# Transformer block: chunked attention, multiscale pooling, gated merge and SwiGLU

A Trainium2 kernel in Tile, and a series of changes to it. Each change is traced through the code, then its result is given.

The kernel streams every weight matrix except `pool_w` as units of up to four 128-row blocks by 256 columns: `nc.sync` loads `raw`, ScalarE rounds it to `hi`, VectorE writes the remainder to `lo`, and TensorE adds three products per block in `panel` or `panel_v`. Most activations stay feature-major, in 2 KiB tiles from the 64-slot `slots` pool and the 16-slot `mid` pool, split into high and low parts in the same way. Attention heads, pooling, the second norm and `finish_tile` are generators that `step()` advances once after each half of a unit, while `later` holds deferred VectorE work for the next step. Tile orders engines through tile dependencies and slot releases, and PSUM is divided into three `d` banks for panels and five `a` banks for all other TensorE work.

## The reference

~~~python
import math
import jax, jax.numpy as jnp
from jax import lax
import numpy as np
D_MODEL = 2048
BATCH = 1
SEQ = 512
DEPTH = 1
CHUNK = 64
LEFT_CHUNKS = 8
BAND = LEFT_CHUNKS + 1
N_HEADS = 16
HEAD_DIM = 64
ATTN_WIDTH = N_HEADS * HEAD_DIM
MAX_REL = 128
POOL_WINDOWS = (2, 4, 8, 16)
N_POOL_GROUPS = len(POOL_WINDOWS)
POOL_WIDTH = D_MODEL // 2
POOL_GROUP = POOL_WIDTH // N_POOL_GROUPS
IN_WIDTH = 3 * ATTN_WIDTH + POOL_WIDTH + 2 * D_MODEL
D_FF = ((8 * D_MODEL + 3 * 256 - 1) // (3 * 256)) * 256
EPS = 1e-6
NEG_INF = -1e30
kernel_name = "hybrid_chunk_attn_pool_gated_block"
def rms_norm(x, g):
    xf = x.astype(jnp.float32)
    y = xf * lax.rsqrt(jnp.mean(xf * xf, axis=-1, keepdims=True) + EPS)
    return (y * g.astype(jnp.float32)).astype(x.dtype)
def chunked_rel_attention(q, k, v, rel_bias):
    B, S, _ = q.shape
    nc = S // CHUNK
    qc = q.reshape(B, nc, CHUNK, N_HEADS, HEAD_DIM)
    pad = ((0, 0), (LEFT_CHUNKS * CHUNK, 0), (0, 0))
    kp = jnp.pad(k, pad).reshape(B, nc + LEFT_CHUNKS, CHUNK, N_HEADS, HEAD_DIM)
    vp = jnp.pad(v, pad).reshape(B, nc + LEFT_CHUNKS, CHUNK, N_HEADS, HEAD_DIM)
    band_idx = jnp.arange(nc)[:, None] + jnp.arange(BAND)[None, :]
    kb = kp[:, band_idx].reshape(B, nc, BAND * CHUNK, N_HEADS, HEAD_DIM)
    vb = vp[:, band_idx].reshape(B, nc, BAND * CHUNK, N_HEADS, HEAD_DIM)
    scale = 1.0 / math.sqrt(HEAD_DIM)
    s = jnp.einsum('bnihd,bnjhd->bhnij', qc, kb).astype(jnp.float32) * scale
    i = jnp.arange(CHUNK)
    j = jnp.arange(BAND * CHUNK)
    dist = LEFT_CHUNKS * CHUNK + i[:, None] - j[None, :]
    rel_idx = jnp.clip(dist, -MAX_REL, MAX_REL) + MAX_REL
    bias = rel_bias.astype(jnp.float32)[:, rel_idx]
    key_pos = (jnp.arange(nc)[:, None] - LEFT_CHUNKS) * CHUNK + j[None, :]
    valid = key_pos >= 0
    s = s + bias[None, :, None]
    s = jnp.where(valid[None, None, :, None, :], s, NEG_INF)
    p = jax.nn.softmax(s, axis=-1).astype(v.dtype)
    o = jnp.einsum('bhnij,bnjhd->bnihd', p, vb)
    return o.reshape(B, S, ATTN_WIDTH)
def multiscale_pool(u, pool_w, pool_scale):
    B, S, _ = u.shape
    uf = u.astype(jnp.float32)
    cs = jnp.concatenate([jnp.zeros((B, 1, POOL_WIDTH), jnp.float32),
                          jnp.cumsum(uf, axis=1)], axis=1)
    t = jnp.arange(S)
    outs = []
    for g, w in enumerate(POOL_WINDOWS):
        sl = slice(g * POOL_GROUP, (g + 1) * POOL_GROUP)
        lo = jnp.maximum(t + 1 - w, 0)
        cnt = (t + 1 - lo).astype(jnp.float32)[None, :, None]
        mean = (cs[:, 1:, sl] - cs[:, lo, sl]) / cnt
        outs.append(mean - uf[..., sl])
    d = jnp.stack(outs, axis=2).astype(u.dtype)
    y = jnp.einsum('bsgc,gce->bsge', d, pool_w).reshape(B, S, POOL_WIDTH)
    return y * pool_scale
def swiglu(h, w_gate_up, w_down):
    gu = h @ w_gate_up
    gate, up = gu[..., :D_FF], gu[..., D_FF:]
    return (jax.nn.silu(gate) * up) @ w_down
def setup_inputs(seed: int = 0) -> dict:
    key = jax.random.key(seed)
    ks = jax.random.split(key, 16)
    f32 = jnp.float32
    def nrm(k, shape, fan_in):
        return jax.random.normal(k, shape, f32) * (fan_in ** -0.5)
    def gain(k, shape):
        return 1.0 + 0.02 * jax.random.normal(k, shape, f32)
    return {
        "x": jax.random.normal(ks[0], (BATCH, SEQ, D_MODEL), f32),
        "norm_mix": gain(ks[1], (DEPTH, D_MODEL)),
        "w_in": nrm(ks[2], (DEPTH, D_MODEL, IN_WIDTH), D_MODEL),
        "rel_bias": 0.1 * jax.random.normal(ks[3], (DEPTH, N_HEADS, 2 * MAX_REL + 1), f32),
        "pool_w": nrm(ks[4], (DEPTH, N_POOL_GROUPS, POOL_GROUP, POOL_GROUP), POOL_GROUP),
        "pool_scale": gain(ks[5], (DEPTH, POOL_WIDTH)),
        "w_branch_a": nrm(ks[6], (DEPTH, ATTN_WIDTH, D_MODEL), ATTN_WIDTH),
        "w_branch_b": nrm(ks[7], (DEPTH, POOL_WIDTH, D_MODEL), POOL_WIDTH),
        "w_out": nrm(ks[8], (DEPTH, D_MODEL, D_MODEL), D_MODEL),
        "norm_ffn": gain(ks[9], (DEPTH, D_MODEL)),
        "w_gate_up": nrm(ks[10], (DEPTH, D_MODEL, 2 * D_FF), D_MODEL),
        "w_down": nrm(ks[11], (DEPTH, D_FF, D_MODEL), D_FF),
        "norm_final": gain(ks[12], (D_MODEL,)),
    }
def reference(x, norm_mix, w_in, rel_bias, pool_w, pool_scale, w_branch_a, w_branch_b,
              w_out, norm_ffn, w_gate_up, w_down, norm_final):
    a0 = 3 * ATTN_WIDTH
    a1 = a0 + POOL_WIDTH
    a2 = a1 + D_MODEL
    for l in range(DEPTH):
        h = rms_norm(x, norm_mix[l])
        z = h @ w_in[l]
        q = z[..., :ATTN_WIDTH]
        k = z[..., ATTN_WIDTH:2 * ATTN_WIDTH]
        v = z[..., 2 * ATTN_WIDTH:a0]
        u = z[..., a0:a1]
        gate_a = jax.nn.sigmoid(z[..., a1:a2])
        gate_b = jax.nn.sigmoid(z[..., a2:])
        y_a = chunked_rel_attention(q, k, v, rel_bias[l])
        y_b = multiscale_pool(u, pool_w[l], pool_scale[l])
        merged = gate_a * (y_a @ w_branch_a[l]) + gate_b * (y_b @ w_branch_b[l])
        x = x + merged @ w_out[l]
        x = x + swiglu(rms_norm(x, norm_ffn[l]), w_gate_up[l], w_down[l])
    return rms_norm(x, norm_final)
_drawn_inputs = setup_inputs
def setup_inputs(seed=0):
    import zlib
    import numpy as np
    out = dict(_drawn_inputs(seed))
    spreads = {}
    factors = {'norm_mix': 5.199,
     'rel_bias': 8.0,
     'pool_scale': 5.705,
     'norm_ffn': 14.193,
     'norm_final': 8.448}
    for name, (base, spread) in spreads.items():
        noise = np.random.default_rng([zlib.crc32(name.encode()), seed]).standard_normal(out[name].shape)
        drawn = base * np.exp(spread * noise) if base else spread * noise
        out[name] = __import__('jax').numpy.asarray(drawn.astype(out[name].dtype))
    for name, factor in factors.items():
        out[name] = (out[name] * factor).astype(out[name].dtype)
    return out
~~~

## The kernel

This version passes the check below.

~~~python
import math
from collections import deque
from contextlib import ExitStack
import concourse.bass as bass
import concourse.tile as tile
from concourse import mybir
from concourse._compat import with_exitstack
from concourse.masks import make_identity
F32 = mybir.dt.float32
F32R = mybir.dt.float32r
AF = mybir.ActivationFunctionType
ALU = mybir.AluOpType
AX = mybir.AxisListType
P = 128
EPS = 1e-6
NEG_INF = -1e30
MAX_REL = 128
WINDOWS = (2, 4, 8, 16)
N_SLOTS = 64
N_SLOTS_B = 16
FF_BLOCKS = (12, 12, 10, 10)
KU = 4
CU = 256
AHEAD = 4
@with_exitstack
def hybrid_block_kernel(
    ctx: ExitStack,
    tc: tile.TileContext,
    x: bass.AP,
    norm_mix: bass.AP,
    w_in: bass.AP,
    rel_bias: bass.AP,
    pool_w: bass.AP,
    pool_scale: bass.AP,
    w_branch_a: bass.AP,
    w_branch_b: bass.AP,
    w_out: bass.AP,
    norm_ffn: bass.AP,
    w_gate_up: bass.AP,
    w_down: bass.AP,
    norm_final: bass.AP,
    out: bass.AP,
):
    nc = tc.nc
    _, S, D = x.shape
    NT = S // P
    KD = D // P
    H = rel_bias.shape[1]
    AW = w_branch_a.shape[1]
    DH = AW // H
    KA = AW // P
    PWID = w_branch_b.shape[1]
    KB = PWID // P
    F = w_down.shape[1]
    KF = F // P
    assert S == 512 and DH == 64 and sum(FF_BLOCKS) == KF
    x = x[0]
    w_in, w_out, w_gate_up, w_down = w_in[0], w_out[0], w_gate_up[0], w_down[0]
    w_branch_a, w_branch_b, pool_w = w_branch_a[0], w_branch_b[0], pool_w[0]
    out = out[0]
    const = ctx.enter_context(tc.tile_pool(name="const", bufs=1))
    stage = ctx.enter_context(tc.tile_pool(name="stage", bufs=1))
    slots = ctx.enter_context(tc.tile_pool(name="slots", bufs=N_SLOTS))
    psum = ctx.enter_context(tc.tile_pool(name="psum", bufs=1, space=bass.MemoryType.PSUM))
    ctx.enter_context(tc.manual_schedule())
    serial = [0]
    def slot(dt=F32, name="t", pool=None):
        serial[0] += 1
        if pool is not None:
            return pool.tile([P, 512], dt, tag="b", name=f"{name}_{serial[0]}")
        return slots.tile([P, 512], dt, tag="t", name=f"{name}_{serial[0]}")
    def bank(kind):
        serial[0] += 1
        return psum.tile([P, 512], F32, tag=kind, name=f"ps{kind}_{serial[0]}", bufs=3 if kind == "d" else 5)
    mm = nc.tensor.matmul
    units = []
    def rows(w, r0, nk, c0, ncol):
        return w[r0:r0 + nk * P, c0:c0 + ncol].rearrange("(k p) c -> p k c", p=P)
    def add_panel(w, nk, c0, r0=0, cuts=None):
        k = 0
        for n in cuts or [KU] * (nk // KU):
            units.append((rows(w, r0 + k * P, n, c0, CU), n))
            k += n
        assert k == nk
    state = {"load": 0, "hi": 0, "lo": 0, "use": 0}
    raw_t, hi_t, lo_t = {}, {}, {}
    def load_to(n):
        while state["load"] < min(n, len(units)):
            i = state["load"]
            ap, nk = units[i]
            raw_t[i] = stage.tile([P, KU, CU], F32, tag="raw", name=f"raw{i}", bufs=AHEAD)
            nc.sync.dma_start(raw_t[i][:, :nk], ap)
            state["load"] += 1
    def hi_to(n):
        while state["hi"] < min(n, len(units)):
            i = state["hi"]
            nk = units[i][1]
            load_to(i + 1)
            hi_t[i] = stage.tile([P, KU, CU], F32R, tag="hi", name=f"hi{i}", bufs=3)
            nc.scalar.activation(hi_t[i][:, :nk], raw_t[i][:, :nk], AF.Copy)
            state["hi"] += 1
    def lo_to(n):
        while state["lo"] < min(n, len(units)):
            i = state["lo"]
            nk = units[i][1]
            hi_to(i + 1)
            lo_t[i] = stage.tile([P, KU, CU], F32R, tag="lo", name=f"lo{i}", bufs=2)
            nc.vector.tensor_tensor(lo_t[i][:, :nk], raw_t[i][:, :nk], hi_t[i][:, :nk].bitcast(F32),
                                    op=ALU.subtract)
            del raw_t[i]
            state["lo"] += 1
    def next_unit():
        i = state["use"]
        state["use"] += 1
        lo_to(i + 1)
        load_to(i + AHEAD)
        return hi_t.pop(i), lo_t.pop(i), units[i][1], i
    active, waiting, later = [], deque(), []
    since = [99]
    spacing = [6]
    def step():
        now, later[:] = list(later), []
        for fn in now:
            fn()
        since[0] += 1
        if waiting and since[0] >= spacing[0]:
            active.append(waiting.popleft())
            since[0] = 0
        for g in list(active):
            if next(g, "end") == "end":
                active.remove(g)
    def drain():
        while active or waiting or later:
            step()
    def product(ps, wh, wl, ah, al, start, stop):
        mm(ps, wh, al, start=start, stop=False)
        mm(ps, wh, ah, start=False, stop=False)
        mm(ps, wl, ah, start=False, stop=stop)
    def panel(nk, ah, al, evac, before=None):
        banks = [bank("d"), bank("d")]
        k0 = 0
        while k0 < nk:
            hi, lo, n, i = next_unit()
            for oc in range(2):
                for k in range(n):
                    kk = k0 + k
                    c = slice(oc * P, (oc + 1) * P)
                    product(banks[oc], hi[:, k, c], lo[:, k, c], ah[kk], al[kk], kk == 0, kk == nk - 1)
                if k0 + n == nk:
                    evac(oc, banks[oc])
                if oc == 0:
                    hi_to(i + 2)
                    if before is not None:
                        before(k0 // KU + 1)
                else:
                    lo_to(i + 2)
                step()
            k0 += n
    def split(src, name, scale=None, pool=None):
        h = slot(F32R, name + "h", pool)
        l = slot(F32R, name + "l", pool)
        if scale is None:
            nc.scalar.activation(h, src, AF.Copy)
            later.append(lambda: nc.vector.tensor_tensor(l, src, h.bitcast(F32), op=ALU.subtract))
        else:
            nc.scalar.activation(h, src, AF.Copy, scale=scale)
            later.append(lambda: nc.vector.scalar_tensor_tensor(
                l, src, scale, h.bitcast(F32), op0=ALU.mult, op1=ALU.subtract))
        return h, l
    def newton(y, a, t):
        nc.vector.tensor_tensor(t, y, y, op=ALU.mult)
        nc.vector.tensor_tensor(t, t, a, op=ALU.mult)
        nc.vector.tensor_scalar(t, t, -0.5, 1.5, op0=ALU.mult, op1=ALU.add)
        nc.vector.tensor_tensor(y, y, t, op=ALU.mult)
    NB = AW // CU
    for i in range(NB):
        for part in range(3):
            add_panel(w_in, KD, part * AW + i * CU)
    for i in range(PWID // CU):
        add_panel(w_in, KD, 3 * AW + i * CU)
    for i in range(D // CU):
        add_panel(w_branch_a, KA, i * CU)
    for i in range(D // CU):
        add_panel(w_in, KD, 3 * AW + PWID + i * CU)
        add_panel(w_in, KD, 3 * AW + PWID + D + i * CU)
        add_panel(w_branch_b, KB, i * CU)
    for i in range(D // CU):
        add_panel(w_out, KD, i * CU)
    def cuts_of(n):
        cuts = []
        while n:
            m = KU if n > 2 * KU or n == KU or n == 2 * KU else min(KU, (n + 1) // 2)
            cuts.append(m)
            n -= m
        return cuts
    ff_order = []
    starts = [sum(FF_BLOCKS[:b]) for b in range(len(FF_BLOCKS))]
    for b, n in enumerate(FF_BLOCKS):
        for f in range(0, n, 2):
            if b == 0 or f > 0:
                ff_order.append(("gu", b, f))
        if b + 1 < len(FF_BLOCKS):
            ff_order.append(("gu", b + 1, 0))
        ff_order.append(("down", b, 0))
    for what, b, f in ff_order:
        if what == "gu":
            c = (starts[b] + f) * P
            add_panel(w_gate_up, KD, c)
            add_panel(w_gate_up, KD, F + c)
        else:
            for i in range(D // CU):
                add_panel(w_down, FF_BLOCKS[b], i * CU, starts[b] * P, cuts_of(FF_BLOCKS[b]))
    xpool = ExitStack()
    xn_pool = xpool.enter_context(tc.tile_pool(name="xn", bufs=1, reuse_waits="tile"))
    xn = [xn_pool.tile([P, NT, 512], F32, name=f"xn{c}") for c in range(D // 512)]
    for c in range(D // 512):
        nc.scalar.dma_start(xn[c], x[:, c * 512:(c + 1) * 512].rearrange("(t p) f -> p t f", p=P))
        if c == 0:
            load_to(1)
            grow = const.tile([2 * KD + KB, P], F32, name="grow")
            nc.scalar.dma_start(grow[0:KD], norm_mix.rearrange("o (k p) -> (o k) p", p=P))
            nc.scalar.dma_start(grow[KD:2 * KD], norm_ffn.rearrange("o (k p) -> (o k) p", p=P))
            nc.scalar.dma_start(grow[2 * KD:], pool_scale.rearrange("o (k p) -> (o k) p", p=P))
    load_to(AHEAD)
    BW = 640
    rb_sb = const.tile([H, BW], F32, name="rb_sb")
    nc.scalar.dma_start(rb_sb[:, 0:2 * MAX_REL + 1], rel_bias[0])
    ident = const.tile([P, P], F32, name="ident")
    make_identity(nc, ident)
    ones = const.tile([P, P], F32, name="ones")
    nc.gpsimd.memset(ones, 1.0)
    onesr = const.tile([P, P], F32R, name="onesr")
    nc.vector.tensor_copy(onesr, ones)
    gains = const.tile([P, 2 * KD + KB], F32, name="gains")
    g_ps = bank("a")
    nc.tensor.transpose(g_ps[:, :2 * KD + KB], grow, ident[:2 * KD + KB, :2 * KD + KB])
    nc.vector.tensor_copy(gains, g_ps[:, :2 * KD + KB])
    xt_dram = tc.dram_tile([KD, P, 512], F32, name="xt_dram")
    XH, XL = [None] * KD, [None] * KD
    def transpose_chunk(c):
        for j in range(4):
            k = 4 * c + j
            ps = bank("a")
            for t in range(NT):
                nc.tensor.transpose(ps[:, t * P:(t + 1) * P], xn[c][:, t, j * P:(j + 1) * P], ident)
            XH[k] = slot(F32R, "xh")
            XL[k] = slot(F32R, "xl")
            g = gains[:, k:k + 1]
            nc.scalar.activation(XH[k], ps, AF.Copy, scale=g)
            nc.vector.scalar_tensor_tensor(XL[k], ps, g, XH[k].bitcast(F32), op0=ALU.mult, op1=ALU.subtract)
            xt = slot(F32, "xt")
            nc.scalar.activation(xt, ps, AF.Copy)
            nc.sync.dma_start(xt_dram[k], xt)
    ssq = const.tile([P, NT, D // 512], F32, name="ssq")
    junk = const.tile([P, 512], F32, name="junk")
    rstd = const.tile([P, NT], F32, name="rstd")
    r_bc = const.tile([P, 512], F32, name="r_bc")
    small = const.tile([P, 2, NT], F32, name="small")
    def squares(c):
        for t in range(NT):
            nc.vector.tensor_tensor_reduce(out=junk, in0=xn[c][:, t], in1=xn[c][:, t], scale=1.0, scalar=0.0,
                                           op0=ALU.mult, op1=ALU.add, accum_out=ssq[:, t, c:c + 1])
    def row_rstd(ss):
        nc.vector.tensor_reduce(small[:, 0], ss, axis=AX.X, op=ALU.add)
        nc.vector.tensor_scalar(small[:, 0], small[:, 0], 1.0 / D, EPS, op0=ALU.mult, op1=ALU.add)
        nc.scalar.activation(rstd, small[:, 0], AF.Sqrt)
        nc.vector.reciprocal(rstd, rstd)
        newton(rstd, small[:, 0], small[:, 1])
    def first_norm():
        for c in range(D // 512):
            squares(c)
            yield
        row_rstd(ssq)
        yield
        ps = bank("a")
        for t in range(NT):
            nc.tensor.transpose(ps[:, t * P:(t + 1) * P], rstd[:, t:t + 1].to_broadcast([P, P]), ident)
        nc.vector.tensor_copy(r_bc, ps)
    rb_dram = tc.dram_tile([H, BW], F32, name="rb_dram")
    last = 2 * MAX_REL
    nc.vector.tensor_copy(rb_sb[:, last + 1:], rb_sb[:, last:last + 1].to_broadcast([H, BW - last - 1]))
    nc.scalar.dma_start(rb_dram, rb_sb)
    Q, K, KL, VS, YA = {}, {}, {}, {}, {}
    LOHALF, HIHALF = slice(0, DH), slice(DH, 2 * DH)
    def evac_q(pair, ps):
        tmp = slot(F32, "qf")
        nc.vector.scalar_tensor_tensor(tmp, ps, 1.0 / math.sqrt(DH), r_bc, op0=ALU.mult, op1=ALU.mult)
        qa, qb = slot(F32R, "qa"), slot(F32R, "qb")
        nc.scalar.activation(qa[LOHALF], tmp[LOHALF], AF.Copy)
        nc.scalar.activation(qb[HIHALF], tmp[HIHALF], AF.Copy)
        def rest():
            nc.vector.tensor_tensor(qa[HIHALF], tmp[LOHALF], qa.bitcast(F32)[LOHALF], op=ALU.subtract)
            nc.vector.tensor_tensor(qb[LOHALF], tmp[HIHALF], qb.bitcast(F32)[HIHALF], op=ALU.subtract)
        later.append(rest)
        Q[2 * pair], Q[2 * pair + 1] = qa, qb
    def evac_k(pair, ps):
        tmp = slot(F32, "kf")
        nc.vector.tensor_tensor(tmp, ps, r_bc, op=ALU.mult)
        ka, kb, kl = slot(F32R, "ka"), slot(F32R, "kb"), slot(F32R, "kl")
        nc.scalar.activation(ka[LOHALF], tmp[LOHALF], AF.Copy)
        nc.scalar.activation(kb[HIHALF], tmp[HIHALF], AF.Copy)
        nc.scalar.activation(ka[HIHALF], tmp[LOHALF], AF.Copy)
        nc.scalar.activation(kb[LOHALF], tmp[HIHALF], AF.Copy)
        def rest():
            nc.vector.tensor_tensor(kl[LOHALF], tmp[LOHALF], ka.bitcast(F32)[LOHALF], op=ALU.subtract)
            nc.vector.tensor_tensor(kl[HIHALF], tmp[HIHALF], kb.bitcast(F32)[HIHALF], op=ALU.subtract)
        later.append(rest)
        K[2 * pair], K[2 * pair + 1] = ka, kb
        KL[pair] = kl
    def panel_v(i, pool):
        banks = [bank("d"), bank("d")]
        k0 = 0
        while k0 < KD:
            hi, lo, n, u = next_unit()
            for b in range(2):
                for k in range(n):
                    kk = k0 + k
                    for t in (2 * b, 2 * b + 1):
                        o = banks[b][:, (t % 2) * CU:(t % 2 + 1) * CU]
                        tok = slice(t * P, (t + 1) * P)
                        first = kk == 0 and t % 2 == 0
                        final = kk == KD - 1
                        mm(o, XH[kk][:, tok], hi[:, k], start=first, stop=False, skip_group_check=True)
                        mm(o, XH[kk][:, tok], lo[:, k], start=False, stop=False, skip_group_check=True)
                        mm(o, XL[kk][:, tok], hi[:, k], start=False, stop=final, skip_group_check=True)
                if k0 + n == KD:
                    for t in (2 * b, 2 * b + 1):
                        evac_v(i, t, banks[b][:, (t % 2) * CU:(t % 2 + 1) * CU], pool)
                if b == 0:
                    hi_to(u + 2)
                else:
                    lo_to(u + 2)
                step()
            k0 += n
    def evac_v(i, t, ps, pool):
        vs = slot(F32R, "vs", pool)
        v4 = vs.rearrange("p (h s d) -> p h s d", s=2, d=DH)
        p3 = ps.rearrange("p (h d) -> p h d", d=DH)
        r = rstd[:, t:t + 1]
        nc.scalar.activation(v4[:, :, 0], p3, AF.Copy, scale=r)
        later.append(lambda: nc.vector.scalar_tensor_tensor(
            v4[:, :, 1], p3, r, v4.bitcast(F32)[:, :, 0], op0=ALU.mult, op1=ALU.subtract))
        VS[i, t] = vs
    S_AT = {3: (0, 0), 2: (1, 0), 0: (1, 384), 1: (2, 0)}
    T_AT = {0: (0, 0), 1: (1, 0), 3: (1, 384), 2: (2, 0)}
    T_LEN = (512, 512, 256)
    def attention(h):
        i, pair, odd = h // (CU // DH), h // 2, h % 2
        hh = h % (CU // DH)
        hi_half = HIHALF if odd else LOHALF
        q, k, kl = Q.pop(h), K.pop(h), KL[pair]
        bias = slot(F32, "bias")
        nc.sync.dma_start(bias, bass.AP(tensor=rb_dram.tensor, offset=rb_dram.offset + h * BW + 1,
                                        ap=[[1, P], [1, 512]]))
        nc.gpsimd.memset(bias[0:64, 0:64], NEG_INF)
        stat = slots.tile([P, 4, NT], F32, tag="stat", name=f"stat{h}", bufs=3)
        mx, neg, den, inv = (stat[:, n] for n in range(4))
        ps = {}
        def scores(t):
            b, c = S_AT[t]
            if c == 0:
                ps[b] = bank("a")
            n = (t + 1) * P
            o = ps[b][:, c:c + n]
            tok = slice(t * P, (t + 1) * P)
            mm(o, q[:, tok], k[:, :n], start=True, stop=False)
            mm(o, q[hi_half, tok], kl[hi_half, :n], start=False, stop=True)
        sc = {}
        def biased(t):
            b, c = S_AT[t]
            if c == 0:
                sc[b] = slot(F32, "sc")
            n = (t + 1) * P
            nc.vector.tensor_tensor_reduce(out=sc[b][:, c:c + n], in0=ps[b][:, c:c + n],
                                           in1=bias[:, 0:n][:, ::-1], scale=1.0, scalar=-3.0e38,
                                           op0=ALU.add, op1=ALU.max, accum_out=mx[:, t:t + 1])
        scores(3)
        scores(2)
        yield
        scores(0)
        scores(1)
        biased(3)
        biased(2)
        yield
        biased(0)
        biased(1)
        nc.vector.tensor_scalar(neg, mx, -1.0, None, op0=ALU.mult)
        yield
        for t in (3, 2, 0, 1):
            b, c = S_AT[t]
            e = sc[b][:, c:c + (t + 1) * P]
            nc.scalar.activation(e, e, AF.Exp, bias=neg[:, t:t + 1], accum_out=den[:, t:t + 1])
        yield
        nc.vector.reciprocal(inv, den)
        for t in (3, 2, 0, 1):
            b, c = S_AT[t]
            e = sc[b][:, c:c + (t + 1) * P]
            nc.vector.tensor_scalar(e, e, inv[:, t:t + 1], None, op0=ALU.mult)
        yield
        tp, ph, pl = {}, {}, {}
        def turn(kt):
            b, c = T_AT[kt]
            if c == 0:
                tp[b] = bank("a")
            for t in range(kt, NT):
                sb, sc0 = S_AT[t]
                o = c + (t - kt) * P
                nc.tensor.transpose(tp[b][:, o:o + P], sc[sb][:, sc0 + kt * P:sc0 + (kt + 1) * P], ident)
        def parts_h(b):
            n = T_LEN[b]
            ph[b] = slot(F32R, "ph")
            nc.scalar.activation(ph[b][:, :n], tp[b][:, :n], AF.Copy)
        def parts_l(b):
            n = T_LEN[b]
            pl[b] = slot(F32R, "pl")
            nc.vector.tensor_tensor(pl[b][:, :n], tp[b][:, :n], ph[b].bitcast(F32)[:, :n], op=ALU.subtract)
        turn(0)
        yield
        parts_h(0)
        turn(1)
        turn(3)
        yield
        parts_l(0)
        parts_h(1)
        turn(2)
        yield
        parts_l(1)
        parts_h(2)
        yield
        parts_l(2)
        o_ps = bank("a")
        n_mm = 2 * NT
        done = 0
        for kt in (0, 1, 2, 3):
            b, c = T_AT[kt]
            n = 512 - kt * P
            for part in (ph, pl):
                mm(o_ps[:, kt * P:], VS[i, kt][:, hh * 2 * DH:(hh + 1) * 2 * DH], part[b][:, c:c + n],
                   start=done == 0, stop=done == n_mm - 1)
                done += 1
        yield
        low = slot(F32, "ol")
        nc.scalar.activation(low[LOHALF], o_ps[HIHALF], AF.Copy)
        yield
        if not odd:
            YA[pair] = slot(F32, "ya")
        nc.vector.tensor_tensor(YA[pair][hi_half], o_ps[LOHALF], low[LOHALF], op=ALU.add)
    def start_hook(u):
        if u < 4:
            transpose_chunk(u)
    midpool = ctx.enter_context(ExitStack())
    mid = None
    transpose_chunk(0)
    hi_to(1)
    norm_gen = first_norm()
    next(norm_gen)
    for i in range(NB):
        if i == 0:
            banks0 = []
            def evac0(oc, ps):
                banks0.append(ps)
                if oc == 1:
                    for _ in norm_gen:
                        pass
                    evac_q(0, banks0[0])
                    evac_q(1, banks0[1])
            def hook0(u):
                start_hook(u)
                next(norm_gen, None)
            panel(KD, XH, XL, evac0, hook0)
            xpool.close()
            mid = midpool.enter_context(tc.tile_pool(name="mid", bufs=N_SLOTS_B, reuse_waits="tile"))
        else:
            panel(KD, XH, XL, lambda oc, ps, i=i: evac_q(2 * i + oc, ps))
        panel(KD, XH, XL, lambda oc, ps, i=i: evac_k(2 * i + oc, ps))
        panel_v(i, mid)
        for h in range(CU // DH):
            waiting.append(attention(i * (CU // DH) + h))
    U = {}
    def evac_u(m, ps):
        U[m] = slot(F32, "u", mid)
        nc.vector.tensor_tensor(U[m], ps, r_bc, op=ALU.mult)
    YAH, YAL = {}, {}
    for i in range(PWID // CU):
        panel(KD, XH, XL, lambda oc, ps, i=i: evac_u(2 * i + oc, ps))
    drain()
    for j in range(KA):
        YAH[j], YAL[j] = split(YA[j], "ya")
    step()
    A = {}
    def evac_a(m, ps):
        A[m] = slot(F32, "a")
        nc.scalar.activation(A[m], ps, AF.Copy)
    for i in range(D // CU):
        panel(KA, YAH, YAL, lambda oc, ps, i=i: evac_a(2 * i + oc, ps))
    inv_cnt = const.tile([P, len(WINDOWS), 16], F32, name="inv_cnt")
    for g, w in enumerate(WINDOWS):
        for t in range(w):
            nc.gpsimd.memset(inv_cnt[:, g, t:t + 1], 1.0 / (t + 1))
    YBH, YBL = {}, {}
    def pooling(g):
        w = WINDOWS[g]
        pw = slot(F32, "pw")
        nc.sync.dma_start(pw.rearrange("p (k e) -> p k e", k=2), pool_w[g].rearrange("(k p) e -> p k e", p=P))
        pwh, pwl = split(pw, "pw")
        yield
        dh, dl = [], []
        for j in range(2):
            u = U.pop(2 * g + j)
            prev, sh = u, 1
            while sh < w:
                s = slot(F32, "s")
                nc.vector.tensor_tensor(s[:, sh:], prev[:, sh:], prev[:, :512 - sh], op=ALU.add)
                nc.vector.tensor_copy(s[:, :sh], prev[:, :sh])
                prev, sh = s, sh * 2
                yield
            d = slot(F32, "d")
            nc.vector.scalar_tensor_tensor(d[:, w:], prev[:, w:], 1.0 / w, u[:, w:], op0=ALU.mult, op1=ALU.subtract)
            nc.vector.tensor_tensor(d[:, :w], prev[:, :w], inv_cnt[:, g, :w], op=ALU.mult)
            nc.vector.tensor_tensor(d[:, :w], d[:, :w], u[:, :w], op=ALU.subtract)
            a, b = split(d, "d")
            dh.append(a)
            dl.append(b)
            yield
        yield
        for e in range(2):
            ps = bank("a")
            for k in range(2):
                c = slice(k * 256 + e * P, k * 256 + (e + 1) * P)
                product(ps, pwh[:, c], pwl[:, c], dh[k], dl[k], k == 0, k == 1)
            m = 2 * g + e
            yield
            YBH[m], YBL[m] = split(ps, "yb", gains[:, 2 * KD + m:2 * KD + m + 1], mid)
            yield
    spacing[0] = 0
    waiting.append((y for g in range(len(WINDOWS)) for y in pooling(g)))
    SG = {}
    def evac_gate(which, m, ps):
        s = slot(F32, "sg")
        nc.vector.tensor_tensor(s, ps, r_bc, op=ALU.mult)
        nc.scalar.activation(s, s, AF.Sigmoid)
        if which == 0:
            later.append(lambda: nc.vector.tensor_tensor(A[m], A[m], s, op=ALU.mult))
        else:
            SG[m] = s
    def evac_b(m, ps):
        s = SG.pop(m)
        nc.vector.tensor_tensor(s, ps, s, op=ALU.mult)
        nc.vector.tensor_tensor(A[m], A[m], s, op=ALU.add)
    MH, ML = {}, {}
    n_blk = D // CU
    for i in range(n_blk):
        panel(KD, XH, XL, lambda oc, ps, i=i: evac_gate(0, 2 * i + oc, ps))
        panel(KD, XH, XL, lambda oc, ps, i=i: evac_gate(1, 2 * i + oc, ps))
        if i == 0:
            drain()
        if i == n_blk - 1:
            XH = XL = None
            for m in range(2 * i):
                MH[m], ML[m] = split(A.pop(m), "m")
        panel(KB, YBH, YBL, lambda oc, ps, i=i: evac_b(2 * i + oc, ps))
    for m in range(2 * n_blk - 2, 2 * n_blk):
        MH[m], ML[m] = split(A.pop(m), "m")
    step()
    X1, HH, HL = {}, {}, {}
    acc = [None]
    def evac_o(m, ps):
        xt = slot(F32, "xt", mid)
        nc.sync.dma_start(xt, xt_dram[m])
        X1[m] = xt
        nc.vector.tensor_tensor(xt, ps, xt, op=ALU.add)
        sq = slot(F32, "sq")
        nc.scalar.activation(sq, xt, AF.Square)
        g = gains[:, KD + m:KD + m + 1]
        def rest():
            if acc[0] is None:
                acc[0] = sq
            else:
                nc.vector.tensor_tensor(acc[0], acc[0], sq, op=ALU.add)
        later.append(rest)
        HH[m], HL[m] = split(xt, "h2", g)
    for i in range(n_blk):
        panel(KD, MH, ML, lambda oc, ps, i=i: evac_o(2 * i + oc, ps))
    MH = ML = None
    r2 = const.tile([P, 512], F32, name="r2")
    def second_norm():
        yield
        yield
        ah, al = split(acc[0], "acc")
        yield
        ps = bank("a")
        mm(ps, onesr, al, start=True, stop=False)
        mm(ps, onesr, ah, start=False, stop=True)
        yield
        var, tmp = slot(F32, "var"), slot(F32, "tmp")
        nc.vector.tensor_scalar(var, ps, 1.0 / D, EPS, op0=ALU.mult, op1=ALU.add)
        nc.scalar.activation(r2, var, AF.Sqrt)
        yield
        nc.vector.reciprocal(r2, r2)
        newton(r2, var, tmp)
    waiting.append(second_norm())
    DHH, DHL, SIL = {}, {}, {}
    def evac_g(f, ps):
        s = slot(F32, "sil")
        nc.vector.tensor_tensor(s, ps, r2, op=ALU.mult)
        nc.scalar.activation(s, s, AF.Silu)
        SIL[f] = s
    def evac_up(f, ps):
        s = SIL.pop(f)
        t = slot(F32, "up")
        nc.vector.tensor_tensor(t, ps, r2, op=ALU.mult)
        nc.vector.tensor_tensor(t, t, s, op=ALU.mult)
        DHH[f], DHL[f] = split(t, "hid")
    ssq2 = const.tile([P, NT, KD], F32, name="ssq2")
    Y, GF = [], []
    def finish_tile(m):
        x2 = X1.pop(m)
        yield
        ps = bank("a")
        for t in range(NT):
            nc.tensor.transpose(ps[:, t * P:(t + 1) * P], x2[:, t * P:(t + 1) * P], ident)
        yield
        for t in range(NT):
            nc.scalar.activation(junk[:, :P], ps[:, t * P:(t + 1) * P], AF.Square, accum_out=ssq2[:, t, m:m + 1])
        for t in range(NT):
            c = slice((m % 4) * P, (m % 4 + 1) * P)
            nc.vector.tensor_tensor(Y[m // 4][t][:, c], ps[:, t * P:(t + 1) * P], GF[m // 4][:, c], op=ALU.mult)
    def evac_d(m, ps, final):
        nc.vector.tensor_tensor(X1[m], ps, X1[m], op=ALU.add)
        if final:
            active.append(finish_tile(m))
    for what, b, f in ff_order:
        if what == "gu":
            f0 = starts[b] + f
            panel(KD, HH, HL, lambda oc, ps, f0=f0: evac_g(f0 + oc, ps))
            panel(KD, HH, HL, lambda oc, ps, f0=f0: evac_up(f0 + oc, ps))
            continue
        final = b == len(FF_BLOCKS) - 1
        if final:
            HH = HL = None
            for c in range(D // 512):
                Y.append([slot(F32, "y") for t in range(NT)])
                g = slot(F32, "gf")
                nc.sync.dma_start(g, bass.AP(tensor=norm_final.tensor, offset=norm_final.offset + c * 512,
                                             ap=[[0, P], [1, 512]]))
                GF.append(g)
        fs = range(starts[b], starts[b] + FF_BLOCKS[b])
        ah, al = [DHH.pop(f) for f in fs], [DHL.pop(f) for f in fs]
        for i in range(n_blk):
            panel(len(ah), ah, al, lambda oc, ps, i=i, final=final: evac_d(2 * i + oc, ps, final))
    drain()
    row_rstd(ssq2)
    for t in range(NT):
        for c in range(D // 512):
            y = Y[c][t]
            if c % 2 == 0:
                nc.vector.tensor_scalar(y, y, rstd[:, t:t + 1], None, op0=ALU.mult)
                nc.sync.dma_start(out[t * P:(t + 1) * P, c * 512:(c + 1) * 512], y)
            else:
                nc.scalar.activation(y, y, AF.Copy, scale=rstd[:, t:t + 1])
                nc.scalar.dma_start(out[t * P:(t + 1) * P, c * 512:(c + 1) * 512], y)
_INS = ["x", "norm_mix", "w_in", "rel_bias", "pool_w", "pool_scale", "w_branch_a", "w_branch_b",
        "w_out", "norm_ffn", "w_gate_up", "w_down", "norm_final"]
_OUT = (1, 512, 2048)
def kernel(**inputs):
    import numpy as np
    import concourse.bacc as bacc
    from concourse.bass_utils import run_bass_kernel_spmd
    nc = bacc.Bacc("TRN2", target_bir_lowering=False, num_devices=1)
    arrays, args = {}, []
    for name in _INS:
        a = np.ascontiguousarray(inputs[name])
        arrays[f"in_{name}"] = a
        args.append(nc.dram_tensor(f"in_{name}", a.shape, mybir.dt.from_np(a.dtype), kind="ExternalInput").ap())
    args.append(nc.dram_tensor("out_0", _OUT, F32, kind="ExternalOutput").ap())
    with tile.TileContext(nc) as tc:
        hybrid_block_kernel(tc, *args)
    r = run_bass_kernel_spmd(nc, [arrays], core_ids=[0])
    return r.results[0]["out_0"]
~~~

## The check

Each version is built for the chip and then run in the instruction-level simulator with its race detector on. The run must end, and the outputs must be finite and agree with the reference within bounds. A version can fail by a data race (a PSUM bank conflict among them), a semaphore race, a deadlock, NaN or inf, wrong values, a read of memory that it has not written, or a refusal by the build. The simulator fills memory that was never written with NaN and refuses most reads of bytes that still belong to an earlier tile. Tile gives a tile its slot at its first write; tiles of one tag take their slots in the order in which the code first writes them, while other ready work may be reordered; a deadlock over slots is found when the kernel is built.

## Change 1, to the kernel above

~~~diff
--- before.py
+++ after.py
@@ -21,7 +21,8 @@
 FF_BLOCKS = (12, 12, 10, 10)
 KU = 4
 CU = 256
-AHEAD = 4
+AHEAD = 3
+SPLIT = 3
 @with_exitstack
 def hybrid_block_kernel(
     ctx: ExitStack,
@@ -96,7 +97,7 @@
             i = state["hi"]
             nk = units[i][1]
             load_to(i + 1)
-            hi_t[i] = stage.tile([P, KU, CU], F32R, tag="hi", name=f"hi{i}", bufs=3)
+            hi_t[i] = stage.tile([P, KU, CU], F32R, tag="hi", name=f"hi{i}", bufs=SPLIT)
             nc.scalar.activation(hi_t[i][:, :nk], raw_t[i][:, :nk], AF.Copy)
             state["hi"] += 1
     def lo_to(n):
@@ -104,7 +105,7 @@
             i = state["lo"]
             nk = units[i][1]
             hi_to(i + 1)
-            lo_t[i] = stage.tile([P, KU, CU], F32R, tag="lo", name=f"lo{i}", bufs=2)
+            lo_t[i] = stage.tile([P, KU, CU], F32R, tag="lo", name=f"lo{i}", bufs=SPLIT)
             nc.vector.tensor_tensor(lo_t[i][:, :nk], raw_t[i][:, :nk], hi_t[i][:, :nk].bitcast(F32),
                                     op=ALU.subtract)
             del raw_t[i]
@@ -112,8 +113,8 @@
     def next_unit():
         i = state["use"]
         state["use"] += 1
-        lo_to(i + 1)
-        load_to(i + AHEAD)
+        lo_to(i + SPLIT)
+        load_to(i + SPLIT + AHEAD)
         return hi_t.pop(i), lo_t.pop(i), units[i][1], i
     active, waiting, later = [], deque(), []
     since = [99]
@@ -148,12 +149,8 @@
                     product(banks[oc], hi[:, k, c], lo[:, k, c], ah[kk], al[kk], kk == 0, kk == nk - 1)
                 if k0 + n == nk:
                     evac(oc, banks[oc])
-                if oc == 0:
-                    hi_to(i + 2)
-                    if before is not None:
-                        before(k0 // KU + 1)
-                else:
-                    lo_to(i + 2)
+                if oc == 0 and before is not None:
+                    before(k0 // KU + 1)
                 step()
             k0 += n
     def split(src, name, scale=None, pool=None):
@@ -326,10 +323,6 @@
                 if k0 + n == KD:
                     for t in (2 * b, 2 * b + 1):
                         evac_v(i, t, banks[b][:, (t % 2) * CU:(t % 2 + 1) * CU], pool)
-                if b == 0:
-                    hi_to(u + 2)
-                else:
-                    lo_to(u + 2)
                 step()
             k0 += n
     def evac_v(i, t, ps, pool):
~~~

The change splits weights three units ahead inside `next_unit`, removes the look-ahead calls from `panel` and `panel_v`, and sets three buffers each for `raw`, `hi` and `lo`. Two things are to be checked: whether the `hi` and `lo` slots that unit i+2 takes belong to a unit whose matmuls are already issued, and whether `load_to(i + SPLIT + AHEAD)` only reuses `raw` slots whose `lo` subtraction comes earlier.

In `next_unit` for unit i, `lo_to(i + SPLIT)` writes `hi` and `lo` through unit i+2. Each tag has three buffers, so unit i+2 takes the slots of unit i-1. Those are read by unit i-1's subtraction and by its matmuls in `panel` or `panel_v`. Both loops call `next_unit` again only after both halves of the previous unit are written, so every reader stands before the new writer.

`load_to(i + SPLIT + AHEAD)` reaches unit i+5. With three `raw` buffers, units i+3 to i+5 take the slots of units i to i+2. The last reader of each is its subtraction in `lo_to`, written by the line above or earlier. The `load_to(i + 1)` inside `hi_to` finds its unit already loaded.

The removed calls reached only unit i+1, which `next_unit` has split already. `stage` holds 3 + 3 + 3 buffers of 4 KiB where it held 4 + 3 + 2, so the space left for `xn` is the same. Every wait for a `raw`, `hi` or `lo` slot points backwards in the code.

Verdict: it passes the check.

Result: the version passed the check.

## Change 2, to the kernel above

~~~diff
--- before.py
+++ after.py
@@ -530,7 +530,7 @@
                 product(ps, pwh[:, c], pwl[:, c], dh[k], dl[k], k == 0, k == 1)
             m = 2 * g + e
             yield
-            YBH[m], YBL[m] = split(ps, "yb", gains[:, 2 * KD + m:2 * KD + m + 1], mid)
+            YBH[m], YBL[m] = split(ps, "yb", gains[:, 2 * KD + m:2 * KD + m + 1])
             yield
     spacing[0] = 0
     waiting.append((y for g in range(len(WINDOWS)) for y in pooling(g)))
~~~

The change allocates the `YBH` and `YBL` tiles from the default `slots` pool instead of the `mid` pool. Two things are to be checked: whether the 64 slots of tag `t` hold `XH`, `XL`, `A`, `YBH`, `YBL` and the gate and pooling temporaries live together, and whether `mid` still hands its 16 slots from `VS` and `U` to `X1` only after their last readers.

At i = 0 the two gate panels make 16 steps, which carry `pooling(0)` and part of `pooling(1)`; `drain()` runs the rest. Tag `t` then holds `XH` 16, `XL` 16, `A` 16 and two `SG` tiles, 50 in all. Each finished group now adds four `YBH` and `YBL` tiles, whose last readers are in `panel(KB, YBH, YBL, ...)` after `drain()`. Two groups make 58.

Group 2 adds `pwh` and `pwl` (60) and the first `dh` and `dl` (62). For j = 1, `d` and its `dh` fill slots 63 and 64. The deferred subtraction must then give the second `dl` a 65th. `d` is freed only by that same subtraction. `dh`, `pwh`, `pwl` and the first pair wait for `product`, which reads this `dl`. `YBH`, `YBL`, `XH`, `XL`, `A` and `SG` have readers after `drain()`. No slot can come free, and the circle is closed.

`mid` is not the obstacle: `evac_o` first writes `X1` after the first two `drain()` calls, behind the last readers of `VS` and `U`.

Verdict: it deadlocks.

Result: the version deadlocked.

~~~text
DeadlockException: Deadlock detected!
Tile dl_581_5002 (needed by I-5004, InstTensorTensor from kernel.py::164) is waiting for a slot of tag 't' of pool 'slots' (bufs=64); all of that tag's slots are held by a_493_4088, a_494_4104, a_497_4154, a_498_4170, a_501_4220, a_502_4236, a_505_4286, a_506_4302, a_509_4352, a_510_4368, a_513_4418, a_514_4434, a_517_4484, a_518_4500, a_521_4550, a_522_4566, d_579_4997, dh_574_4984, dh_580_5001, dl_575_4985, pwh_568_4967, pwl_569_4968, sg_554_4906, sg_556_4927, xh_11_147, xh_15_159, xh_21_195, xh_25_207, xh_29_219, xh_33_231, xh_37_277, xh_3_123, xh_41_289, xh_45_301, xh_49_313, xh_53_359, xh [cut]
If the tiles on a line above must be live at the same time, raise bufs= for their tag or give some of them another tag.
  line 676, in kernel: with tile.TileContext(nc) as tc:
~~~

## Change 3, to the kernel above

~~~diff
--- before.py
+++ after.py
@@ -148,12 +148,8 @@
                     product(banks[oc], hi[:, k, c], lo[:, k, c], ah[kk], al[kk], kk == 0, kk == nk - 1)
                 if k0 + n == nk:
                     evac(oc, banks[oc])
-                if oc == 0:
-                    hi_to(i + 2)
-                    if before is not None:
-                        before(k0 // KU + 1)
-                else:
-                    lo_to(i + 2)
+                if oc == 0 and before is not None:
+                    before(k0 // KU + 1)
                 step()
             k0 += n
     def split(src, name, scale=None, pool=None):
~~~

The change removes the `hi_to(i + 2)` and `lo_to(i + 2)` calls from `panel`, keeping the `before` hook after the first output half and the look-ahead in `panel_v`. Two things are to be checked: whether `next_unit` alone writes each unit's `hi` and `lo` before its matmuls, and whether `load_to(i + AHEAD)` still finds each `raw` slot released by an earlier `lo` subtraction.

`next_unit` for unit i calls `lo_to(i + 1)`, and `lo_to` calls `hi_to(i + 1)` before its own subtraction. A unit not yet split is therefore written there, before `return` gives its tiles to `product`. After `panel_v` the counters already cover unit u+1, and the next `lo_to` writes nothing. In `panel`, `hi` of unit i takes the slot of unit i-3 and `lo` that of unit i-2. In `panel_v`, unit u+1 takes those of u-2 and u-1. The matmuls of all these units are written earlier, so both writes wait only on older work.

`load_to(i + AHEAD)` reaches unit i+3, which takes the `raw` slot of unit i-1 among four. That slot's last reader is the subtraction of unit i-1, written in `next_unit` for i-1 or before. At i = 0 nothing is loaded, because units 0 to 3 already are.

The `before` hook still follows the first half: `transpose_chunk(u)` runs in unit u-1, ahead of the matmuls that read that chunk.

Verdict: it passes the check.

Result: the version passed the check.

## Change 4, to the kernel above

~~~diff
--- before.py
+++ after.py
@@ -21,7 +21,8 @@
 FF_BLOCKS = (12, 12, 10, 10)
 KU = 4
 CU = 256
-AHEAD = 4
+AHEAD = 3
+SPLIT = 3
 @with_exitstack
 def hybrid_block_kernel(
     ctx: ExitStack,
@@ -112,8 +113,8 @@
     def next_unit():
         i = state["use"]
         state["use"] += 1
-        lo_to(i + 1)
-        load_to(i + AHEAD)
+        lo_to(i + SPLIT)
+        load_to(i + SPLIT + AHEAD)
         return hi_t.pop(i), lo_t.pop(i), units[i][1], i
     active, waiting, later = [], deque(), []
     since = [99]
~~~

The change makes `next_unit` split three units ahead and load six ahead, with three `raw` buffers, leaving `hi` at three buffers and `lo` at two. Two things are to be checked: whether the matmuls that free `lo` of unit i can finish without work queued behind the `lo` write of unit i+2, and whether each `raw` slot is released before the load that reuses it.

`next_unit` for unit i writes `lo` of unit i+2, and two buffers make it take unit i's slot, whose matmuls come later. Suppose Vector keeps strict code order. Matmuls complete in program order (the Trainium skill, "TensorE: Matmul & The Clock Gate"), so unit i's second half follows the TensorE work of the `step()` between its halves. Heads start six steps apart, from a first-half step, so that step holds odd attention parts: scores in part 1, `turn(1)` and `turn(3)` in part 7. Their inputs come from earlier steps, and with `turn(0)` they hold four of five banks. The matmuls reading `pl[2]`, written in the same part 10, fall after second halves, as do the matmuls of `second_norm` and the transposes of `first_norm`. `pooling` and `finish_tile` read results of earlier units there; `transpose_chunk` needs four banks already freed, and a panel's new `d` banks were evacuated in earlier units. Nothing behind the `lo` write is needed.

`load_to(i + SPLIT + AHEAD)` reaches unit i+5, which takes the `raw` slot of unit i+2. Its last reader is the subtraction written just before. The load waits for unit i, but is first read in `next_unit` for unit i+3, and the transfers queued behind it feed no TensorE work before unit i's second half.

Verdict: it passes the check.

Result: the version passed the check.

## Change 5, on top of change 4

~~~diff
--- before.py
+++ after.py
@@ -97,7 +97,7 @@
             i = state["hi"]
             nk = units[i][1]
             load_to(i + 1)
-            hi_t[i] = stage.tile([P, KU, CU], F32R, tag="hi", name=f"hi{i}", bufs=3)
+            hi_t[i] = stage.tile([P, KU, CU], F32R, tag="hi", name=f"hi{i}", bufs=SPLIT)
             nc.scalar.activation(hi_t[i][:, :nk], raw_t[i][:, :nk], AF.Copy)
             state["hi"] += 1
     def lo_to(n):
@@ -105,7 +105,7 @@
             i = state["lo"]
             nk = units[i][1]
             hi_to(i + 1)
-            lo_t[i] = stage.tile([P, KU, CU], F32R, tag="lo", name=f"lo{i}", bufs=2)
+            lo_t[i] = stage.tile([P, KU, CU], F32R, tag="lo", name=f"lo{i}", bufs=SPLIT)
             nc.vector.tensor_tensor(lo_t[i][:, :nk], raw_t[i][:, :nk], hi_t[i][:, :nk].bitcast(F32),
                                     op=ALU.subtract)
             del raw_t[i]
@@ -327,10 +327,6 @@
                 if k0 + n == KD:
                     for t in (2 * b, 2 * b + 1):
                         evac_v(i, t, banks[b][:, (t % 2) * CU:(t % 2 + 1) * CU], pool)
-                if b == 0:
-                    hi_to(u + 2)
-                else:
-                    lo_to(u + 2)
                 step()
             k0 += n
     def evac_v(i, t, ps, pool):
~~~

The change sizes the `hi` and `lo` tags by `SPLIT`, giving `lo` a third buffer, and removes the `hi_to(u + 2)` and `lo_to(u + 2)` calls from `panel_v`. Two things are to be checked: whether the `lo` write of unit i+2 waits only on matmuls issued before it, and whether `next_unit` has already split every unit that the removed calls would reach.

In `next_unit` for unit i, `lo_to(i + SPLIT)` writes `lo` of unit i+2. With three buffers it takes the slot of unit i-1, read by both halves of that unit's matmuls. The loops write both halves before they call `next_unit` again, so for that slot the subtraction waits only on TensorE work in front of it. `hi` of unit i+2 takes unit i-1's slot under the same order.

The third `lo` buffer costs 4 KiB, which brings `stage` to nine buffers, 36 KiB. The kernel before these changes also holds nine, 4 + 3 + 2, so the space left for `xn` is the same.

In `panel_v`, the removed `hi_to(u + 2)` and `lo_to(u + 2)` write only while their counters are below u+2. `next_unit` for unit u has already run `lo_to(u + SPLIT)`, which leaves both at u+3 or at `len(units)`. The calls wrote nothing, so no tile loses its writer.

Verdict: it passes the check.

Result: the version passed the check.

## Change 6, on top of change 3

~~~diff
--- before.py
+++ after.py
@@ -21,7 +21,8 @@
 FF_BLOCKS = (12, 12, 10, 10)
 KU = 4
 CU = 256
-AHEAD = 4
+AHEAD = 3
+SPLIT = 3
 @with_exitstack
 def hybrid_block_kernel(
     ctx: ExitStack,
@@ -322,10 +323,6 @@
                 if k0 + n == KD:
                     for t in (2 * b, 2 * b + 1):
                         evac_v(i, t, banks[b][:, (t % 2) * CU:(t % 2 + 1) * CU], pool)
-                if b == 0:
-                    hi_to(u + 2)
-                else:
-                    lo_to(u + 2)
                 step()
             k0 += n
     def evac_v(i, t, ps, pool):
~~~

The change lowers `AHEAD` to three, adds an unused constant `SPLIT`, and removes the `hi_to(u + 2)` and `lo_to(u + 2)` calls from `panel_v`. Two things are to be checked: whether three `raw` buffers suffice for `load_to(i + AHEAD)` once `lo_to(i + 1)` has run, and whether `next_unit` alone writes `hi` and `lo` of each unit before `panel_v` multiplies by them.

`AHEAD` also sets the buffers of `raw`, now three. In `next_unit` for unit i, `load_to(i + AHEAD)` reaches unit i+2, which takes the slot of unit i-1. That slot's readers are the ScalarE copy and the subtraction of unit i-1, both written by `next_unit` for i-1 or before. At the start `load_to(AHEAD)` fills all three buffers with units 0 to 2. The first reuse is unit 3 in `next_unit` for unit 1, after unit 0's subtraction. The load inside `hi_to` finds its unit present, so three buffers suffice.

In `panel_v`, `next_unit` now does all the splitting: `lo_to(i + 1)` calls `hi_to(i + 1)`, which writes `hi`, and then writes `lo`, before the loop's `mm` calls read either. `hi` of unit i takes the slot of unit i-3 among three, and `lo` that of unit i-2 among two. The matmuls of units i-3 and i-2, and the subtraction that reads the old `hi`, are written before this call. No write waits on later work, and `SPLIT` is read nowhere.

Verdict: it passes the check.

Result: the version passed the check.

## Change 7, on top of change 1

~~~diff
--- before.py
+++ after.py
@@ -105,7 +105,7 @@
             i = state["lo"]
             nk = units[i][1]
             hi_to(i + 1)
-            lo_t[i] = stage.tile([P, KU, CU], F32R, tag="lo", name=f"lo{i}", bufs=SPLIT)
+            lo_t[i] = stage.tile([P, KU, CU], F32R, tag="lo", name=f"lo{i}", bufs=2)
             nc.vector.tensor_tensor(lo_t[i][:, :nk], raw_t[i][:, :nk], hi_t[i][:, :nk].bitcast(F32),
                                     op=ALU.subtract)
             del raw_t[i]
~~~

The change sets the `lo` tag to two buffers while `next_unit` keeps splitting three units ahead through `lo_to(i + SPLIT)`. Two things are to be checked: whether the matmuls of unit i that free the `lo` slot for unit i+2 can finish without Vector work queued behind that write, and whether the loads reusing `raw` slots can proceed while that `lo` write waits.

`lo_to(i + SPLIT)` writes `lo` of unit i+2 ahead of unit i's matmuls, and two buffers make it take unit i's slot. Suppose all later Vector work queues behind it. Matmuls complete in program order (the Trainium skill, "TensorE: Matmul & The Clock Gate"), so unit i's second half needs the TensorE work of the `step()` between its halves. A unit makes two steps, and heads start six apart from a first-half step. That step holds `scores(3)` and `scores(2)` of one head and `turn(1)`, `turn(3)` of another, fed by earlier steps, with four of five banks held. The `o_ps` matmuls, whose `pl[2]` comes from their own step, fall after second halves, as do those of `second_norm` and the transposes of `first_norm`. Between halves `pooling` and `finish_tile` read earlier units' results; `transpose_chunk` needs four freed banks, and a panel's new `d` banks were evacuated in earlier units. The circle stays open.

The load of unit i+5 takes the `raw` slot of unit i+2 and does wait for that subtraction. Units i+3 and i+4 use slots freed by older ones. A `bias`, `pw` or `xt` transfer behind it feeds no TensorE work before unit i's second half.

Verdict: it passes the check.

Result: the version passed the check.
